# A change to a kernel

A Trainium2 kernel in raw Bass. Each change is traced through the code before it is run; then its result is given, and at the end why.

## The inputs

From the reference program:

~~~python
D_MODEL = 1024
BATCH = 1
SEQ = 256
DEPTH = 1
CHUNK = 64
D_MIX = D_MODEL
CONV_WIDTH = D_MIX // 2
CONV_GROUPS = 8
CONV_K = 3
HGRN_WIDTH = D_MIX - CONV_WIDTH
HGRN_HEADS = 4
HGRN_DK = HGRN_WIDTH // HGRN_HEADS
HGRN_DV = HGRN_WIDTH // HGRN_HEADS
N_PROJ_SLOTS = 7
PROJ_WIDTH = 3 * CONV_WIDTH + 4 * HGRN_WIDTH
MEM_LEN = 256
XATTN_HEADS = 4
XATTN_HEAD_DIM = D_MODEL // XATTN_HEADS
N_GROUPS = 4
EXPERTS_PER_GROUP = 4
N_EXPERTS = N_GROUPS * EXPERTS_PER_GROUP
TOPK_IN_GROUP = 2
D_EXPERT = D_MODEL // 2
EPS = 1e-6
D_RNN = 1344
LRU_BLOCKS = 4
LRU_BLOCK_W = D_RNN // LRU_BLOCKS
CONV_W = 4
LRU_C = 8.0
N_HEADS = 16
HEAD_DIM = 64
N_KV_GROUPS = 4
HEADS_PER_GROUP = N_HEADS // N_KV_GROUPS
CMP_BLOCK = 32
CMP_STRIDE = 16
SEL_BLOCK = 64
N_SELECT = 16
WINDOW = 512
PHI_HIDDEN = 256
Q_BLOCK = 32
SEL_FORCED = 1e4
NEG_INF = -1e30
REL_BUCKETS = 32
REL_MAX_DIST = 128
D_FF = 4 * D_MODEL
NORM_EPS = 1e-6
Q_W = N_HEADS * HEAD_DIM
KV_W = N_KV_GROUPS * HEAD_DIM
def setup_inputs(seed=0):
    out = dict(first_inputs(seed))
    for name, value in second_inputs(seed + 1).items():
        if name != "x":
            out[name + "_2"] = value
    return out
def setup_inputs(seed=0):
    import zlib
    import numpy as np
    out = dict(_drawn_inputs(seed))
    spreads = {}
    factors = {'hgrn_norm': 3.069,
     'xattn_norm': 8.0,
     'mem_norm': 8.0,
     'b_group': 59.445,
     'b_expert': 24.98,
     'gate_a_b_2': 8.0,
     'gate_x_b_2': 5.295,
     'phi_k_pe_2': 8.0,
     'phi_v_pe_2': 3.624,
     'q_norm_2': 8.0,
     'kc_norm_2': 8.0,
     'ks_norm_2': 8.0,
     'kw_norm_2': 8.0,
     'ffn_norm': 5.204}
    for name, (base, spread) in spreads.items():
        noise = np.random.default_rng([zlib.crc32(name.encode()), seed]).standard_normal(out[name].shape)
        drawn = base * np.exp(spread * noise) if base else spread * noise
        out[name] = __import__('jax').numpy.asarray(drawn.astype(out[name].dtype))
    for name, factor in factors.items():
        out[name] = (out[name] * factor).astype(out[name].dtype)
    return out
~~~

## The kernel

This version passes the check below. Parts that the changes do not touch are left out, as marked.

~~~python
from contextlib import ExitStack
import numpy as np
import concourse.bass as bass
from concourse import mybir
F32 = mybir.dt.float32
F32R = mybir.dt.float32r
ALU = mybir.AluOpType
ACT = mybir.ActivationFunctionType
AX = mybir.AxisListType
EPS = 1e-6
SLOT = 2048
RING = 4
# ... lines 13 to 23 left out
    def add(name, js, parts=128, n=2048):
# ... lines 25 to 27 left out
        add(t, range(2 if t in ("hf", "hq", "hi", "hg", "cc", "cx", "cb") else 4))
# ... lines 29 to 85 left out
n_sq n_rs n_dg n_ev n_mu n_hi n_lo sw_hi sw sv_d sv_a sp ev_a ev_d x_add xf x4
hi_eo hg_f hg_k hg_ln hg_b hg_eb hg_kd0 hg_kd1 hg_kd hg_qe kdt hs_d hs_e hs_k hs_q hs_sm
ya_h ya hs_s os_q os_v os_r os_s os_o yb0 yb_h yb
xs_mx xs_e xs_p xt_a xt_d xo_c xo_h xo hh_h hh r_lg r_bi cmb oh pa og xn xn_h xn_l xg pt ht_h ht_l ht_p y_h y_l bi_t bc_z bl_h bl gn_c gn hr_q hr_r hr_v hr qn
# ... lines 90 to 92 left out
ACT_READS = ([("hf", 0), ("hf", 1), ("hq", 0), ("hq", 1), ("hi", 0), ("hi", 1)] + [("k", j) for j in range(4)]
             + [("v", j) for j in range(4)] + [("hg", 0), ("hg", 1), ("cc", 0), ("cc", 1)] + [("q", j) for j in range(4)]
             + [("silu", x_) for x_ in range(EXPERTS)] + [(t, i) for t in ("ksvs", "kwvw", "q2a", "q2b") for i in range(2)]
             + [("ug", 0), ("ug", 1), ("w1", 0), ("w1", 1)] + [("ug", j) for j in range(2, 6)]
             + [(t, j) for t in ("ga", "gb") for j in range(4)] + [(t, j) for t, j in RNN if t == "ur"] + [("min", j) for j in range(16)])
DVE_READS = ([("cx", 0), ("cx", 1), ("cb", 0), ("cb", 1)] + [("hid", x_) for x_ in range(EXPERTS)] + [("kcvc", 0), ("kcvc", 1)])
# ... lines 99 to 104 stand in the diff
             ("ur", 5), ("step", 0, 2), ("step", 1, 0), ("conv", 5), ("lru", 2), ("step", 0, 3), ("step", 1, 1), ("step", 0, 4), ("gates", 2),
             ("pb", 0), ("step", 1, 2), ("step", 2, 0), ("pbe", 0), ("lru", 3), ("step", 1, 3), ("step", 2, 1), ("step", 1, 4), ("gates", 3),
             ("pb", 1), ("step", 2, 2), ("step", 3, 0), ("pbe", 1), ("pb", 2), ("step", 2, 3), ("step", 3, 1), ("pbe", 2),
             ("pb", 3), ("step", 2, 4), ("step", 3, 2), ("pbe", 3), ("step", 3, 3), ("step", 3, 4),
             ("pa", 0), ("pa", 1), ("pae", 0), ("pa", 2), ("pa", 3), ("pae", 1), ("pa", 4), ("pa", 5), ("pae", 2), ("pa", 6), ("pa", 7), ("pae", 3)]
def build(nc, x, mem, cst, sml, bcon, fng, moe, weights, table, out):
    plan = unit_plan()
    at = {key: n for n, (key, _, _) in enumerate(plan)}
# ... lines 113 to 116 left out
    slots, before = [], []
    extra = range(at["up", 0], at["down", 2 * EXPERTS - 1] + 1)
    last = {}
    for n in range(len(plan)):
        allowed = range(RING + 2) if n in extra else range(RING)
        slot = min(allowed, key=lambda a: (last.get(a, -1), a))
        slots.append(slot)
        before.append(last.get(slot))
        last[slot] = n
    lows = {}
    for n, (key, _, _) in enumerate(plan):
# ... lines 128 to 132 left out
    with ExitStack() as ctx:
# ... lines 134 to 160 left out
        banks = [ctx.enter_context(nc.psum_tensor(f"bank{i}", [128, 512], F32)) for i in range(8)]
        def C(name):
            return Ct[:, c_at[name][0]:c_at[name][1]]
        def S(name):
            return St[:, s_at[name][0]:s_at[name][1]]
# ... lines 166 to 182 left out
        HF, HQ, KK, B_, EB, QE, KD = (room(1024).rearrange("p (h t) -> p h t", h=4) for _ in range(7))
        V_, VE, VO, KDT = (room(1024).rearrange("p (i f) -> p i f", i=2) for _ in range(4))
# ... lines 185 to 187 left out
        MEMX = room(2048).rearrange("p (i f) -> p i f", i=2)
        E_ = [room(1024) for _ in range(3)]
        ORH = room2(1024).re("p (h t) -> p h t", h=4)
# ... lines 191 to 193 left out
        SG = MEMX[:, 1, :].rearrange("p (h t) -> p h t", h=4)
        YA, OR, YAH = (at_word(area0 + a, 1024).re("p (h t) -> p h t", h=4) for a in (4096, 4096 + 2048, 4096 + 3072))
        SR = [E_[2][:, 0:512], E_[2][:, 512:1024], MEMX[:, 0, 0:512], MEMX[:, 0, 512:1024]]
        SR = [r.rearrange("p (h v) -> p h v", h=4) for r in SR]
        SM = [E_[hp][:, 0:512].rearrange("p (a t) -> p a t", t=128) for hp in range(2)]
        O2, RS = HQ, KD
# ... lines 200 to 263 left out
        BL = [BLP[:, 960 * p:960 * p + 960].re("p (i g c) -> p i g c", i=16, g=4) for p in range(2)]
# ... lines 265 to 293 left out
        cw2 = S("cw2")[0:112, :].rearrange("p (j c) -> p j c", j=4)
        cb2 = S("cb2")[0:112, :]
# ... lines 296 to 303 left out
        TURNS = [(0, X, S("g_mix"), XT, XH, False), (1, MEMX, S("g_mem"), MT, MTH, False), (2, X, S("g_xa"), XT, XH, False),
                 (3, X, S("g_ffn"), XT, XH, False), (4, X, gain2, XR, XRH, True), (4, X, gain2, XT, XH, False),
                 (5, X, S("g_mlp"), XT, XH, False)]
        SUMS = [0, 4, 8, 12, 16, 24]
        SCALES = [0, 2, 4, 6, 8, 12]
        bank_at, full = {}, {}
# ... lines 310 to 315 left out
                return spare[slots[n] - RING][0:parts, 0:w]
            return ring[0:parts, slots[n] * SLOT:slots[n] * SLOT + w]
        def head(h):
# ... lines 319 to 324 stand in the diff
        @block.tensor
        def _(e):
            rotation = [list(range(8)), 0]
            freed = {}
            done = Chain(s["pe_done"])
            begun, ended = set(), set()
            def let_go():
                begun.difference_update(ended)
                ended.clear()
            def take(key):
                order = [b for b in rotation[0]]
                while order[rotation[1] % len(order)] in begun:
                    rotation[1] += 1
                b = order[rotation[1] % len(order)]
                rotation[1] += 1
                bank_at[key] = b
                if b in freed:
                    e.wait_ge(s[freed[b][0]], freed[b][1])
                return b
# ... lines 344 to 347 left out
            def turn(q, a):
                _, src, _, _, _, back = TURNS[q]
                i, hf = a // 2, a % 2
                b = take(("turn", q, a))
                for j in range(4):
                    m = e.matmul(banks[b][:, j * 128:(j + 1) * 128], src[:, i, (4 * hf + j) * 128:(4 * hf + j + 1) * 128],
# ... lines 354 to 435 left out
            for j, c in ((1, 0), (1, 1)):
                proj_t("hf", j, c, 8, 128, XTT, "ev_a")
            for j in range(2):
                for c in range(2):
                    proj_t("hq", j, c, 8, 128, XTT, "ev_a")
# ... lines 441 to 448 left out
            def fill_kv(f):
                if f == 0:
                    wait_turn(1)
                if f < len(FILL_KV):
                    name, j, c = FILL_KV[f]
                    if name == "k":
                        proj_t("k", j, c, 8, 128, (MT, MTH), "ev_a")
# ... lines 456 to 459 left out
            for i in range(2):
                b = take(("kdt", i))
                e.wait_ge(s["hg_kd"], 1)
                for h in range(4):
# ... lines 464 to 531 stand in the diff
                e.wait_ge(s["x_add"], a + 1)
                turn(2, a)
            scale_row(2)
            for j in range(4):
                for c in range(2):
                    proj_t("q", j, c, 8, 128, XTT, "ev_a", turned=2 if (j, c) == (0, 0) else None)
            e.wait_ge(s["ev_a"], READ_AT["q", 3])
            for h in range(4):
                b = take(("xs", h))
# ... lines 541 to 544 left out
                full["xs", h] = done(m)
                freed[b] = ("xs_e", h + 1)
            for h in range(4):
                b = take(("xt", h))
# ... lines 549 to 552 left out
                full["xt", h] = done(m)
                freed[b] = ("xt_d" if h % 2 else "xt_a", h // 2 + 1)
            for h in range(4):
                b = take(("xo", h))
# ... lines 557 to 616 left out
            def turn_hidden(x_):
                b = take(("th", x_))
                e.wait_ge(s["ev_d"], READ_AT["hid", x_])
# ... lines 620 to 695 left out
            def dense_lhs(k, i):
                if k % 2 == 0 and i == 0:
                    e.wait_ge(s["hh"], k // 2 + 1)
# ... lines 699 to 765 left out
            e.wait_ge(s["ev_a"], READ_AT["w1", 1])
# ... lines 767 to 994 left out
        def _(e):
            own = Chain(s["c_act"])
            reads = [0]
            def read_out(key, instruction):
                reads[0] += 1
                assert READ_AT[key] == reads[0], key
                instruction.then_inc(s["ev_a"], 1)
            def high(n):
                if n < len(plan):
# ... lines 1004 to 1006 left out
                    e.activation(high_of(n).r, slot_of(n).f, ACT.Copy).then_inc(s["w_hi"], 1)
# ... lines 1008 to 1016 left out
            def turn_high(q):
                _, _, _, dst, dst_high, _ = TURNS[q]
                for p in range(4):
                    e.wait_ge(s["n_mu"], 4 * q + p + 1)
                    e.activation(dst_high[pair(p)].r, dst[pair(p)].f, ACT.Copy).then_inc(s["n_hi"], 1)
# ... lines 1022 to 1037 left out
            e.activation(SH.r, WS.f, ACT.Copy).then_inc(s["sw_hi"], 1)
# ... lines 1039 to 1069 left out
            def fill_kv(f):
                if 1 <= f <= len(FILL_KV):
# ... lines 1072 to 1074 left out
                    if name == "v" and j % 2 == 1:
# ... lines 1076 to 1079 left out
                        read_out(("v", j - 1 + c), e.activation(VM[:, c, (j // 2) * 512:(j // 2 + 1) * 512],
                                                                banks[bank_at["v", j - 1, c]][:, :], ACT.Copy))
# ... lines 1082 to 1085 left out
            for i in range(2):
                e.wait_ge(s["pe_done"], full["kdt", i])
                e.activation(KDT[:, i, :], banks[bank_at["kdt", i]][:, :], ACT.Copy).then_inc(s["kdt"], 1)
            for r in range(16):
                ev = E_[r % 3][:, 0:64 * (16 - r)].rearrange("p (a t) -> p a t", a=64)
                e.wait_ge(s["hs_d"], r + 1)
                e.activation(ev, ev, ACT.Exp).then_inc(s["hs_e"], 1)
                fill_kv(2 + r)
            def fill_mix(f):
                if f >= 1:
                    name, j, c = FILL_MIX[f - 1]
                    if c == 1 and name == "hg":
                        wait_unit((name, j))
                        read_out((name, j), e.activation(SG[pair(j)], banks[bank_at[name, j]][:, :].rearrange("p (j t) -> p j t", j=2), ACT.Silu))
                    if c == 1 and name == "cc":
                        copy_out((name, j), CC[pair(j)])
                    if c == 1 and name == "cb":
                        e.wait_ge(s["ev_d"], READ_AT["cb", j])
# ... lines 1104 to 1123 stand in the diff
            e.dma_start(MOE, moe).then_inc(s["l_g"], 16)
            for a in range(4):
                e.wait_ge(s["x_add"], a + 1)
                square(2, X, a)
# ... lines 1128 to 1138 left out
            for h in (0, 2):
                e.wait_ge(s["pe_done"], full["xt", h])
                e.activation(PT[:, :, h, :], banks[bank_at["xt", h]][:, :].rearrange("p (m t) -> p m t", m=2), ACT.Copy).then_inc(s["xt_a"], 1)
            for h in range(4):
                e.wait_ge(s["pe_done"], full["xo", h])
                e.activation(OT[pair(h)].f, banks[bank_at["xo", h]][:, :].rearrange("p (c t) -> p c t", c=2), ACT.Copy).then_inc(s["xo_c"], 1)
                e.wait_ge(s["xo_c"], h + 1)
                e.activation(OTH[pair(h)].r, OT[pair(h)].f, ACT.Copy).then_inc(s["xo_h"], 1)
# ... lines 1147 to 1154 left out
            e.activation(LGT[0:20, :], banks[bank_at["rl"]][0:20, 0:256], ACT.Copy).then_inc(s["r_lg"], 1)
            ahead(("gate", 0))
            e.wait_ge(s["xn"], 1)
            e.activation(XMH.r, XM.f, ACT.Copy).then_inc(s["xn_h"], 1)
# ... lines 1159 to 1169 left out
            for a in range(2):
                e.wait_ge(*((s["ht_p"], 1) if a == 0 else (s["ev_d"], READ_AT["hid", 0])))
                e.activation(HI[pair(a)].r, HH[pair(a)].f, ACT.Copy).then_inc(s["hh_h"], 1)
            def gathered(g):
                for c in range(2):
                    for half, dst in enumerate((XGH, XG)):
                        e.wait_ge(s["pe_done"], full["xg", g, c, half])
                        if g >= 2:
                            e.wait_ge(s["w_used"], at["up", 2 * last_of(g - 2) + 1] + 1)
                        e.activation(dst[g % 2].r[:, 4 * c:4 * c + 4, :], banks[bank_at["xg", g, c, half]][:, :].rearrange("p (c s) -> p c s", c=4),
                                     ACT.Copy).then_inc(s["xg"], 1)
            def hidden_high(x_):
# ... lines 1182 to 1184 left out
                e.activation(HTH[x_ % 2].r, banks[bank_at["th", x_]][:, :].rearrange("p (c s) -> p c s", c=4), ACT.Copy).then_inc(s["ht_h"], 1)
            def outcome_high(g):
# ... lines 1187 to 1189 left out
                for h in range(2):
                    e.activation(YEH.r[:, h, :], banks[bank_at["dn", g, h]][:, :], ACT.Copy).then_inc(s["y_h"], 1)
# ... lines 1192 to 1194 left out
            for x_ in range(1, EXPERTS):
# ... lines 1196 to 1201 left out
                if x_ >= 3:
                    e.wait_ge(s["ev_d"], READ_AT["hid", x_ - 2])
# ... lines 1204 to 1224 left out
            def block_high(p):
                e.wait_ge(s["ev_d"], READ_AT["kcvc", p])
                e.activation(BLH[:, 960 * p:960 * p + 960].r, BLP[:, 960 * p:960 * p + 960].f, ACT.Copy).then_inc(s["bl_h"], 1)
# ... lines 1228 to 1256 left out
            e.activation(GNT[0:48, :], banks[bank_at["gn"]][0:48, 0:256], ACT.Copy).then_inc(s["gn_c"], 1)
            e.wait_ge(s["ev_a"], READ_AT["q2b", 1])
            for i in range(2):
                if i == 1:
                    e.wait_ge(s["hr_r"], 1)
                e.activation(sqv[:, 0:1536], QK[:, i * 1536:(i + 1) * 1536], ACT.Square).then_inc(s["hr_q"], 1)
            e.wait_ge(s["hr_v"], 1)
            e.activation(hr, hr, ACT.Sqrt).then_inc(s["hr"], 1)
# ... lines 1265 to 1284 left out
            e.activation(KCN[0:15, :, 0, :], banks[b][0:15, 0:256].rearrange("p (g d) -> p g d", g=4), ACT.Copy).then_inc(s["kc_v"], 1)
            ahead(("ug", 3))
            gelu_out(3)
            for sg in range(4):
                e.wait_ge(s["pe_done"], full["kt", sg])
                e.activation(KT[:, sg // 2, 2 * (sg % 2):2 * (sg % 2) + 2, :], banks[bank_at["kt", sg]][:, :].rearrange("p (j t) -> p j t", j=2),
                             ACT.Copy, scale=S("kn")[:, sg // 2:sg // 2 + 1]).then_inc(s["kt"], 1)
# ... lines 1292 to 1297 left out
            for gh in range(2):
                e.wait_ge(s["pe_done"], full["pct", gh])
                e.activation(PCT[:, 2 * gh:2 * gh + 2, :], banks[bank_at["pct", gh]][:, :].rearrange("p (j t) -> p j t", j=2), ACT.Copy).then_inc(s["pct"], 1)
            def turned_p(g):
# ... lines 1302 to 1304 left out
                e.activation(PTb[g % 4][:, 0:256], banks[bank_at["at0", g // 2]][:, 256 * (g % 2):256 * (g % 2) + 256], ACT.Copy).then_inc(s["at_ta"], 1)
                e.wait_ge(s["pe_done"], full["at1", g])
                e.activation(PTb[g % 4][:, 256:768], banks[bank_at["at1", g]][:, :], ACT.Copy).then_inc(s["at_ta"], 1)
            for p in range(10):
# ... lines 1309 to 1327 left out
                if p >= 2:
                    e.wait_ge(s["pe_done"], full["ao", 2 * p - 3])
                    e.activation(YB.f[:, p - 2, :], banks[bank_at["ao", p - 2]][:, 256:512], ACT.Copy).then_inc(s["at_y"], 1)
            def lru_step(bk, step):
# ... lines 1332 to 1354 left out
                if step == 2:
                    e.wait_ge(s["lr_m"], bk + 1)
                    e.activation(M, M, ACT.Sqrt, scale=-1.0).then_inc(s["lr_sq"], 1)
                if step == 4:
                    xc = slice(3 * bk, 3 * bk + 3)
                    e.wait_ge(s["lr_gy"], bk + 1)
                    e.activation(GEH[:, xc, :].r, GE[:, xc, :].f, ACT.Copy).then_inc(s["gy_h"], 1)
            for what, *a in RNN_ORDER:
# ... lines 1363 to 1365 left out
                elif what == "conv":
# ... lines 1367 to 1378 left out
                    e.activation(XCH[pair(j)].r, XC[pair(j)].f, ACT.Copy).then_inc(s["xc_h"], 1)
                elif what == "ybs":
                    e.wait_ge(s["at_y"], 2 * j + 2)
                    e.activation(YBH[pair(j)].r, YB[pair(j)].f, ACT.Copy).then_inc(s["yb2_h"], 1)
                elif what == "step":
                    lru_step(*a)
                elif what == "pae":
                    e.wait_ge(s["mg2d"], j + 1)
                    e.activation(GAH[pair(j)].r, GA[pair(j)].f, ACT.Copy).then_inc(s["mg_h"], 1)
# ... lines 1388 to 1393 left out
            def relu_out(j, u):
# ... lines 1395 to 1400 left out
                e.activation(ZH[j % 3][pair(u)].r, Z[j % 3][pair(u)].f, ACT.Copy).then_inc(s["z_h"], 1)
# ... lines 1402 to 1416 left out
        def _(e):
            own = Chain(s["c_dve"])
            reads = [0]
            def after(k):
                e.wait_ge(s["c_dve"], k)
# ... lines 1422 to 1433 left out
            def low_of(value, value_high):
                return e.tensor_tensor(value.r, value.f, value_high.r.bitcast(F32), ALU.subtract)
            def spread_gain(q, a):
# ... lines 1437 to 1439 left out
                e.tensor_tensor(dst[tile_cut(hf, 1 - i if back else i)].f, banks[bank_at["turn", q, a]][:, :].rearrange("p (j t) -> p j t", j=4),
                                gain_of[:, 4 * hf:4 * hf + 4].unsqueeze(2).to_broadcast([128, 4, 128]), ALU.mult).then_inc(s["n_ev"], 1)
            def diagonal(q, i):
# ... lines 1443 to 1445 left out
                e.tensor_scalar(dg[2 * (q % 2) + i], C("rev") if back else ident, rows[r][k][5], None, ALU.mult).then_inc(s["n_dg"], 1)
# ... lines 1447 to 1452 left out
            def turn_low(q, p):
                _, _, _, dst, dst_high, _ = TURNS[q]
                e.wait_ge(s["n_hi"], 4 * q + p + 1)
                low_of(dst[pair(p)], dst_high[pair(p)]).then_inc(s["n_lo"], 1)
# ... lines 1457 to 1505 left out
            low_of(WS, SH).then_inc(s["sw"], 1)
# ... lines 1507 to 1523 left out
            e.wait_ge(s["ev_a"], READ_AT["hf", 1])
# ... lines 1525 to 1543 left out
            for i in range(2):
                e.wait_ge(s["ev_a"], READ_AT["hi", i])
                e.tensor_scalar(VE[:, i, :], V_[:, i, :], C("par")[:, 0:1], None, ALU.mult)
                e.tensor_scalar(VO[:, i, :], V_[:, i, :], C("par")[:, 1:2], None, ALU.mult).then_inc(s["hi_eo"], 1)
            normalise(1)
            e.wait_ge(s["hg_b"], 1)
            e.tensor_tensor(kd16, b16[:, :, 15:16].to_broadcast([128, 64, 16]), b16, ALU.subtract).then_inc(s["hg_kd0"], 1)
# ... lines 1551 to 1555 left out
            for r in range(16):
                n = 16 - r
                ev = E_[r % 3][:, 0:64 * n].rearrange("p (a t) -> p a t", a=64)
                if r >= 3:
                    e.wait_ge(s["pe_done"], full["sc", r - 3])
                e.tensor_tensor(ev, b16[:, :, r:16], b16[:, :, r:r + 1].to_broadcast([128, 64, n]), ALU.subtract).then_inc(s["hs_d"], 1)
                e.wait_ge(s["hs_e"], r + 1)
# ... lines 1563 to 1577 stand in the diff
                        read_out((name, p), e.tensor_tensor(U[:, 2 * p:2 * p + 2, 2:258], banks[bank_at[name, p]][:, :].rearrange("p (j t) -> p j t", j=2),
                                                            CC[pair(p)], ALU.mult))
                        e.wait_ge(s["ev_d"], READ_AT["cx", p])
                        after(k_pad)
                        for h in (2 * p, 2 * p + 1):
                            after(own(e.tensor_scalar(CV[:, h, :], U[:, h, 0:256], cw[:, h:h + 1], None, ALU.mult)))
                            after(own(e.scalar_tensor_tensor(out=CV[:, h, :], in0=U[:, h, 1:257], scalar=cw[:, 4 + h:5 + h], in1=CV[:, h, :],
                                                             op0=ALU.mult, op1=ALU.add)))
                            after(own(e.scalar_tensor_tensor(out=CV[:, h, :], in0=U[:, h, 2:258], scalar=cw[:, 8 + h:9 + h], in1=CV[:, h, :],
                                                             op0=ALU.mult, op1=ALU.add)))
                    if c == 1 and name == "cb":
                        wait_unit((name, p))
                        read_out((name, p), e.tensor_tensor(YA.f[pair(p)], banks[bank_at[name, p]][:, :].rearrange("p (j t) -> p j t", j=2),
                                                            CV[pair(p)], ALU.mult))
                        e.wait_ge(s["ya_h"], p + 1)
# ... lines 1593 to 1598 stand in the diff
                e.wait_ge(s["pe_done"], full["ds", j - 1])
                if j == 1:
                    e.tensor_copy(dst, banks[b][:, :].rearrange("p (h v) -> p h v", h=4)).then_inc(s["hs_s"], 1)
                else:
                    if j >= 5:
                        e.wait_ge(s["pe_done"], full["o", j - 4])
                    e.wait_ge(s["hg_eb"], 1)
                    e.wait_ge(s["hs_s"], j - 1)
                    for h in range(4):
# ... lines 1608 to 1635 stand in the diff
            for j in range(4):
                ahead(("q", j))
            for h in range(4):
                a = slice(2 * h, 2 * h + 2)
# ... lines 1640 to 1643 left out
                after(own(e.reciprocal(xri[:, a], xsm[:, a])))
# ... lines 1645 to 1650 left out
            for h in range(4):
                e.wait_ge(s["xo_h"], h + 1)
                low_of(OT[pair(h)], OTH[pair(h)]).then_inc(s["xo"], 1)
# ... lines 1654 to 1656 left out
            def b4(a):
                return a.unsqueeze(2).to_broadcast([128, 2, 4])
            def first_of(dst, n, src, most):
                eq, c = hits[:, n], hits[:, 3 + n]
                after(own(e.tensor_reduce(most, src, AX.X, ALU.max)))
                after(own(e.tensor_tensor(eq[:, :, 1:5], src, b4(most), ALU.is_equal)))
                after(own(e.tensor_tensor_scan(c.rearrange("p i n -> p (i n)"), seg, eq.rearrange("p i n -> p (i n)"), 0.0, ALU.mult, ALU.max)))
                return e.tensor_tensor(dst, c[:, :, 1:5], c[:, :, 0:4], ALU.subtract)
            def route_group():
                e.wait_ge(s["pe_done"], full["rt"])
                e.tensor_tensor(LG, banks[bank_at["rt"]][:, 0:40].rearrange("p (i n) -> p i n", i=2),
                                S("br").unsqueeze(1).to_broadcast([128, 2, 20]), ALU.add).then_inc(s["r_bi"], 1)
# ... lines 1669 to 1721 left out
            def hidden(x_):
                wait_unit(("up", 2 * x_ + 1))
                e.wait_ge(s["ev_a"], READ_AT["silu", x_])
# ... lines 1725 to 1742 left out
                    e.tensor_tensor(xs, banks[bank_at["add", 3 + g, a]][:, :], xs, ALU.add).then_inc(s["x_add"], 1)
# ... lines 1744 to 1753 left out
            low_of(XM, XMH).then_inc(s["xn_l"], 1)
# ... lines 1755 to 1759 left out
            e.wait_ge(s["ev_a"], READ_AT["silu", 0])
# ... lines 1761 to 1766 left out
            for a in range(2):
                e.wait_ge(s["hh_h"], a + 1)
                low_of(HH[pair(a)], HI[pair(a)]).then_inc(s["hh"], 1)
# ... lines 1770 to 1812 left out
            def blocks(p):
                wait_unit(("kcvc", p))
                o = banks[bank_at["kcvc", p]][:, :].rearrange("p (j t) -> p j t", j=2)
                for g in range(4):
                    for par in range(2):
                        lo, hi = 64 * (g % 2), 64 * par
                        src, dst = o[lo:lo + 64, g // 2, :], BL[p].f[hi:hi + 64, :, g, :]
# ... lines 1820 to 1825 left out
                low_of(BLP[:, 960 * p:960 * p + 960], BLH[:, 960 * p:960 * p + 960]).then_inc(s["bl"], 1)
# ... lines 1827 to 1848 left out
            e.reciprocal(hr, hs).then_inc(s["hr_v"], 1)
# ... lines 1850 to 1867 left out
            e.tensor_scalar(cs, cs, 1.0 / 64, EPS, ALU.mult, ALU.add).then_inc(s["kc_m"], 1)
            e.wait_ge(s["kc_p"], 1)
            e.tensor_tensor(KCN[0:15, :, 1, :], kr, cs.unsqueeze(2).to_broadcast([15, 4, 64]), ALU.mult)
            e.tensor_tensor(KCN[0:15, :, 2, :], kr, cs.unsqueeze(2).to_broadcast([15, 4, 64]), ALU.mult).then_inc(s["kc_n"], 1)
# ... lines 1872 to 1877 left out
            e.tensor_scalar(KCT.rearrange("p g c -> p (g c)"), banks[bank_at["kct"]][:, 0:60], S("kcn"), None, ALU.mult).then_inc(s["kct"], 1)
# ... lines 1879 to 1889 left out
            e.tensor_tensor(cf, cf, cm.unsqueeze(2).to_broadcast([128, 32, 15]), ALU.subtract).then_inc(s["cs_m"], 1)
# ... lines 1891 to 1909 left out
            for p in range(8):
                for h in (2 * p, 2 * p + 1):
# ... lines 1912 to 1915 left out
                    e.tensor_tensor(P0, banks[bank_at["as0", h]][:, 0:256].rearrange("p (s n) -> p s n", s=2),
                                    BI0[:, h, :].unsqueeze(1).to_broadcast([128, 2, 128]), ALU.add).then_inc(s["at_ev"], 1)
                    e.wait_ge(s["pe_done"], full["as1", h])
                    e.tensor_tensor(P1, banks[bank_at["as1", h]][:, :].rearrange("p (s n) -> p s n", s=2),
                                    BI1[:, h, :].unsqueeze(1).to_broadcast([128, 2, 256]), ALU.add).then_inc(s["at_ev"], 1)
# ... lines 1921 to 1931 left out
            def lru_step(bk, step):
# ... lines 1933 to 1943 left out
                if step == 4:
                    xc = slice(3 * bk, 3 * bk + 3)
                    e.wait_ge(s["gy_h"], bk + 1)
                    low_of(GE[:, xc, :], GEH[:, xc, :]).then_inc(s["gy"], 1)
            for what, *a in RNN_ORDER:
# ... lines 1949 to 1951 left out
                elif what == "conv":
                    e.wait_ge(s["ev_a"], READ_AT["ur", j])
# ... lines 1954 to 1962 left out
                    low_of(XC[pair(j)], XCH[pair(j)]).then_inc(s["xc"], 1)
                elif what == "ybs":
                    e.wait_ge(s["yb2_h"], j + 1)
                    low_of(YB[pair(j)], YBH[pair(j)]).then_inc(s["yb2"], 1)
                elif what == "step":
                    lru_step(*a)
                elif what == "pbe":
                    wait_unit(("pb", j))
                    e.wait_ge(s["ev_a"], READ_AT["gb", j])
                    e.scalar_tensor_tensor(out=GB[pair(j)], in0=GB[pair(j)], scalar=1.0, in1=banks[bank_at["pb", j]][:, :].rearrange("p (c t) -> p c t", c=2),
                                           op0=ALU.add, op1=ALU.mult).then_inc(s["gb_o"], 1)
                elif what == "pae":
                    wait_unit(("pa", 2 * j + 1))
                    e.wait_ge(s["ev_a"], READ_AT["ga", j])
# ... lines 1977 to 1979 left out
                    low_of(GA[pair(j)], GAH[pair(j)]).then_inc(s["mg"], 1)
# ... lines 1981 to 1983 left out
            def squared(j, u):
                e.wait_ge(s["ev_a"], READ_AT["min", 2 * j + u])
# ... lines 1986 to 1988 left out
                low_of(zz, ZH[j % 3][pair(u)]).then_inc(s["z"], 1)
# ... lines 1990 to 2009 left out
        def _(e):
# ... lines 2011 to 2015 left out
            half = C("nh")[:, 0:1]
            def scales(r):
                for i in range(2):
# ... lines 2019 to 2025 left out
                    e.tensor_tensor(t[5], t[5], half, ALU.pow).then_inc(s["n_rs"], 1)
            def scales_of_two(r):
                for i in range(2):
# ... lines 2029 to 2041 left out
                    e.tensor_tensor(t[5], t[5], half, ALU.pow).then_inc(s["n_rs"], 1)
                for i in range(2):
                    e.tensor_tensor(rows[r][i][4], rows[r][i][4], half, ALU.pow).then_inc(s["n_rs"], 1)
# ... lines 2045 to 2051 left out
            e.wait_ge(s["ev_a"], READ_AT["hq", 1])
            e.tensor_tensor(QE, EB, HQ, ALU.mult).then_inc(s["hg_qe"], 1)
            for r in range(16):
                ev = E_[r % 3][:, 0:64 * (16 - r)].rearrange("p (a t) -> p a t", a=64)
                e.wait_ge(s["hs_k"], r + 1)
                e.tensor_tensor(ev, ev, q16[:, :, r:16], ALU.mult).then_inc(s["hs_q"], 1)
# ... lines 2058 to 2063 left out
            e.tensor_tensor(cs, cs, C("nh")[0:15, 0:4], ALU.pow).then_inc(s["kc_p"], 1)
# ... lines 2065 to 2109 left out
        def _(e):
            e.dma_start(X[:, 1, :], x[:, 1, :]).then_inc(s["l_x1"], 16)
            e.dma_start(Ct[:, 0:CST_FIRST], cst[:, 0:CST_FIRST]).then_inc(s["l_c"], 16)
            for n, (key, parts, w) in enumerate(plan):
# ... lines 2114 to 2122 left out
                if name in ("gate", "up", "down") and j >= 32:
# ... lines 2124 to 2128 left out
                    src = weights[bass.ds(start, parts * w)].rearrange("(p f) -> p f", p=parts)
                else:
                    src = weights[offset_of[key]:offset_of[key] + parts * w].rearrange("(p f) -> p f", p=parts)
                e.dma_start(slot_of(n).f, src).then_inc(s[f"w{slots[n]}"], 16)
# ... lines 2133 to 2162 left out
    I = {k: _np.asarray(v) for k, v in inputs.items()}
# ... lines 2164 to 2260 left out
~~~

## The check

Each version is built for the chip and then run in the instruction-level simulator with its race detector on. The run must end, and the outputs must be finite and agree with the reference within bounds. A version can fail by a data race, a semaphore race, a deadlock, NaN or inf, wrong values, a read of memory that it has not written, or a refusal by the build. The simulator fills memory that was never written with NaN and refuses most reads of bytes that still belong to an earlier tile.

## Change 1, to the kernel above

~~~diff
--- before.py
+++ after.py
@@ -99,6 +99,7 @@
 READ_AT = {key: n + 1 for keys in (ACT_READS, DVE_READS) for n, key in enumerate(keys)}
 FILL_KV = [("k", j, c) for j in range(4) for c in range(2)] + [("v", 2 * j + u, i) for j in range(2) for u in range(2) for i in range(2)]
 FILL_MIX = [(t, j, c) for t in ("hg", "cc", "cx", "cb") for j in range(2) for c in range(2)]
+MIX_AT = {j: f + 1 for f, j in enumerate(j for j in range(1, 16) if j not in (4, 8, 12))}
 FILL_GATE = [(t, j, c) for t in ("ga", "gb") for j in range(4) for c in range(2)]
 RNN_ORDER = [("ur", 0), ("conv", 0), ("ur", 1), ("ybs", 0), ("conv", 1), ("ur", 2), ("ybs", 1), ("conv", 2), ("ur", 3), ("ybs", 2),
              ("conv", 3), ("lru", 0), ("ybs", 3), ("gates", 0), ("ur", 4), ("step", 0, 0), ("conv", 4), ("lru", 1), ("step", 0, 1), ("gates", 1),
@@ -319,6 +320,8 @@
             return 64 * (h % 2), h // 2, h // 4
         def tile_cut(c, i):
             return (slice(None), slice(4 * c, 4 * c + 4), slice(i * 128, (i + 1) * 128))
+        def half(i):
+            return slice(None), slice(0, 4), slice(128 * i, 128 * i + 128)
         def pair(p):
             return (slice(None), slice(2 * p, 2 * p + 2))
         block = ctx.enter_context(nc.Block())
@@ -464,68 +467,86 @@
                     m = e.transpose(banks[b][:, h * 128:(h + 1) * 128], KD[:, h, i * 128:(i + 1) * 128], ident)
                 full["kdt", i] = done(m)
                 freed[b] = ("kdt", i + 1)
-            sc = [take(("sc", hp)) for hp in range(2)]
+            sc = [take(("sc", i)) for i in range(2)]
             rotation[0] = [b for b in range(8) if b not in sc]
             for r in range(16):
                 n = 16 - r
-                ev = E_[r % 3][:, 0:64 * n].rearrange("p (a t) -> p a t", a=64)
+                ev = E_[r % 3][:, 0:64 * n].rearrange("p (h c t) -> p h c t", h=4, c=16)
                 fill_kv(2 + r)
                 e.wait_ge(s["hs_q"], r + 1)
-                for hp in range(2):
-                    o = banks[sc[hp]][:, :].rearrange("p (a t) -> p a t", t=16)[:, :, r:16]
-                    m = e.matmul(o, C("sel")[:, 15 - r:15 - r + 128], ev[:, 32 * hp:32 * hp + 32, :], start=r == 0, stop=r == 15)
+                for i in range(2):
+                    o = banks[sc[i]][:, :].rearrange("p (h c t) -> p h c t", h=4, c=8)[:, :, :, r:16]
+                    m = e.matmul(o, C("sel")[:, 15 - r:15 - r + 128], ev[:, :, 8 * i:8 * i + 8, :], start=r == 0, stop=r == 15)
                 full["sc", r] = done(m)
             def fill_mix(f):
                 name, j, c = FILL_MIX[f]
                 proj_t(name, j, c, 8, 128, XTT, "ev_a" if name in ("hg", "cc") else "ev_d")
             fill_mix(0)
             e.wait_ge(s["ev_a"], READ_AT["hi", 1])
-            for hp in range(2):
-                e.wait_ge(s["hs_sm"], hp + 1)
-                for hh in range(2):
-                    for i in range(2):
-                        h = 2 * hp + hh
-                        e.matmul(banks[sc[hp]][:, hh * 256 + i * 128:hh * 256 + (i + 1) * 128], V_[:, i, h * 128:(h + 1) * 128],
-                                 SM[hp][:, 2 * hh + i, :], start=hh == 0 and i == 0, stop=False, skip_group_check=True)
+            for i in range(2):
+                e.wait_ge(s["hs_sm"], i + 1)
+                for h in range(4):
+                    e.matmul(banks[sc[i]][:, h * 128:(h + 1) * 128], V_[:, i, h * 128:(h + 1) * 128], SM[i][:, h, :],
+                             start=h == 0, stop=False, skip_group_check=True)
             e.wait_ge(s["kdt"], 2)
             e.wait_ge(s["hi_eo"], 2)
-            def put_ds(j):
-                i, q, src = j // 8, (j % 8) // 2, VO if j % 2 else VE
-                b = take(("ds", j))
+            let_go()
+            for j in range(4):
+                take(("ds", j))
+            four = [bank_at["ds", j] for j in range(4)]
+            rotation[0] = [b for b in rotation[0] if b not in four]
+            def put_ds(*js):
                 for h in range(4):
-                    m = e.matmul(banks[b][:, h * 128:(h + 1) * 128], KDT[32 * q:32 * q + 32, i, h * 128:(h + 1) * 128],
-                                 src[32 * q:32 * q + 32, i, h * 128:(h + 1) * 128], start=True, stop=True)
-                full["ds", j] = done(m)
-                freed[b] = ("hs_s", j + 1)
-            put_ds(0)
+                    for j in js:
+                        i, q, src = j // 8, (j % 8) // 2, VO if j % 2 else VE
+                        bank_at["ds", j] = four[j % 4]
+                        if h == 0 and j >= 4:
+                            e.wait_ge(s["hs_s"], j - 3)
+                        m = e.matmul(banks[four[j % 4]][:, h * 128:(h + 1) * 128], KDT[32 * q:32 * q + 32, i, h * 128:(h + 1) * 128],
+                                     src[32 * q:32 * q + 32, i, h * 128:(h + 1) * 128], start=True, stop=True)
+                        if h == 3:
+                            full["ds", j] = done(m)
+            def sum_rows(i):
+                let_go()
+                b = take(("os", i))
+                e.wait_ge(s["os_q"], i + 1)
+                full["os", i] = done(e.matmul(banks[b][:, :].rearrange("p (h t) -> p h t", h=4), C("ones"), O2[half(i)], start=True, stop=True))
+                freed[b] = ("os_v", i + 1)
+            put_ds(0, 2)
+            put_ds(1, 3)
             for j in range(1, 16):
-                if j < 15:
-                    put_ds(j)
-                if j < 12:
-                    fill_mix(j)
+                if j in MIX_AT:
+                    fill_mix(MIX_AT[j])
                 e.wait_ge(s["hs_s"], j)
                 e.wait_ge(s["hg_qe"], 1)
+                i = j // 8
                 for h in range(4):
-                    c0 = (h % 2) * 256 + 16 * j
-                    m = e.matmul(banks[sc[h // 2]][:, c0:c0 + 16], SR[j % 4][:, h, :], QE[:, h, 16 * j:16 * j + 16],
-                                 start=False, stop=j == 15, skip_group_check=True)
+                    c0 = h * 128 + 16 * (j % 8)
+                    m = e.matmul(banks[sc[i]][:, c0:c0 + 16], SR[j % 4][:, h, :], QE[:, h, 16 * j:16 * j + 16],
+                                 start=False, stop=j % 8 == 7, skip_group_check=True)
                 full["o", j] = done(m)
-            fill_mix(12)
-            for hp in range(2):
-                b = take(("os", hp))
-                e.wait_ge(s["os_q"], hp + 1)
-                full["os", hp] = done(e.matmul(banks[b][:, :], C("ones"), O2[:, 2 * hp:2 * hp + 2, :], start=True, stop=True))
-                freed[b] = ("os_v", hp + 1)
-                freed[sc[hp]] = ("os_o", hp + 1)
-            for f in range(13, 16):
+                if j in (3, 4, 7, 8, 11):
+                    put_ds(j + 1, j + 3)
+                if j == 12:
+                    put_ds(13)
+                if j == 9:
+                    sum_rows(0)
+            for j in range(11, 15):
+                freed[four[j % 4]] = ("hs_s", j + 1)
+            rotation[0] = [b for b in range(8) if b not in sc]
+            fill_mix(13)
+            sum_rows(1)
+            for i in range(2):
+                freed[sc[i]] = ("os_o", i + 1)
+            for f in range(14, 16):
                 fill_mix(f)
             rotation[0] = list(range(8))
             def y_lhs(k, i):
                 cut = (slice(None), k % 4, slice(i * 128, (i + 1) * 128))
                 if k == 0 and i == 0:
                     e.wait_ge(s["ya"], 2)
-                if k == 4 and i == 0:
-                    e.wait_ge(s["yb"], 2)
+                if k == 4:
+                    e.wait_ge(s["yb"], i + 1)
                 return (YAH[cut], YA[cut]) if k < 4 else (ORH[cut], OR[cut])
             add_back(0, [("out", j) for j in range(4)], y_lhs)
             for a in range(4):
@@ -1104,20 +1125,32 @@
                         e.activation(YAH[pair(j)].r, YA[pair(j)].f, ACT.Copy).then_inc(s["ya_h"], 1)
                 if f < len(FILL_MIX) and FILL_MIX[f][2] == 0:
                     ahead(FILL_MIX[f][:2])
-            for f in range(12):
+            def squares_of_half(i):
+                e.wait_ge(s["pe_done"], full["o", 8 * i + 7])
+                e.activation(O2[half(i)], banks[bank_at["sc", i]][:, :].rearrange("p (h t) -> p h t", h=4), ACT.Square).then_inc(s["os_q"], 1)
+            def root_of_half(i):
+                e.wait_ge(s["os_r"], i + 1)
+                e.activation(RS[half(i)], RS[half(i)], ACT.Sqrt).then_inc(s["os_s"], 1)
+            def high_of_half(i):
+                e.wait_ge(s["yb0"], i + 1)
+                e.activation(ORH[half(i)].r, OR[half(i)].f, ACT.Copy).then_inc(s["yb_h"], 1)
+            for f in range(8):
                 fill_mix(f)
-            e.wait_ge(s["pe_done"], full["o", 15])
-            for hp in range(2):
-                e.activation(O2[pair(hp)], banks[bank_at["sc", hp]][:, :].rearrange("p (h t) -> p h t", h=2), ACT.Square).then_inc(s["os_q"], 1)
+            squares_of_half(0)
+            fill_mix(8)
+            fill_mix(9)
+            root_of_half(0)
+            fill_mix(10)
+            fill_mix(11)
+            high_of_half(0)
             fill_mix(12)
-            for hp in range(2):
-                e.wait_ge(s["os_r"], hp + 1)
-                e.activation(RS[pair(hp)], RS[pair(hp)], ACT.Sqrt).then_inc(s["os_s"], 1)
-            for f in range(13, 17):
-                fill_mix(f)
-            for hp in range(2):
-                e.wait_ge(s["yb0"], hp + 1)
-                e.activation(ORH[pair(hp)].r, OR[pair(hp)].f, ACT.Copy).then_inc(s["yb_h"], 1)
+            squares_of_half(1)
+            fill_mix(13)
+            root_of_half(1)
+            fill_mix(14)
+            fill_mix(15)
+            high_of_half(1)
+            fill_mix(16)
             for j in range(4):
                 ahead(("out", j))
             e.wait_ge(s["x_add"], 4)
@@ -1563,15 +1596,19 @@
                 e.tensor_tensor(ev, ev, k16[:, :, r:r + 1].to_broadcast([128, 64, n]), ALU.mult).then_inc(s["hs_k"], 1)
                 fill_kv(2 + r)
             e.wait_ge(s["pe_done"], full["sc", 15])
-            for hp in range(2):
-                e.tensor_tensor(SM[hp], banks[bank_at["sc", hp]][:, :].rearrange("p (a t) -> p a t", t=128),
+            for i in range(2):
+                e.tensor_tensor(SM[i], banks[bank_at["sc", i]][:, :].rearrange("p (a t) -> p a t", t=128),
                                 C("bdiag").unsqueeze(1).to_broadcast([128, 4, 128]), ALU.mult).then_inc(s["hs_sm"], 1)
             wait_unit(("v", 3))
             k_pad = own(e.memset(U[:, :, 0:2], 0.0))
             cw = S("cw")
+            gated = []
             def fill_mix(f):
                 if f >= 1:
                     name, p, c = FILL_MIX[f - 1]
+                    if c == 1 and name == "hg":
+                        e.wait_ge(s["ev_a"], READ_AT["hg", p])
+                        gated.append(own(e.tensor_tensor(SG[pair(p)], SG[pair(p)], S("hn")[:, 2 * p:2 * p + 2].unsqueeze(2).to_broadcast([128, 2, 256]), ALU.mult)))
                     if c == 1 and name == "cx":
                         wait_unit((name, p))
                         e.wait_ge(s["ev_a"], READ_AT["cc", p])
@@ -1593,6 +1630,23 @@
                         low_of(YA[pair(p)], YAH[pair(p)]).then_inc(s["ya"], 1)
                 if f < len(FILL_MIX) and FILL_MIX[f][2] == 0:
                     ahead(FILL_MIX[f][:2])
+            def gate_half(i):
+                e.wait_ge(s["pe_done"], full["o", 8 * i + 7])
+                after(gated[-1])
+                e.tensor_tensor(OR[half(i)].f, banks[bank_at["sc", i]][:, :].rearrange("p (h t) -> p h t", h=4), SG[half(i)], ALU.mult).then_inc(s["os_o"], 1)
+            def mean_of_half(i):
+                e.wait_ge(s["pe_done"], full["os", i])
+                e.tensor_scalar(RS[half(i)], banks[bank_at["os", i]][:, :].rearrange("p (h t) -> p h t", h=4), 1.0 / 128, EPS,
+                                ALU.mult, ALU.add).then_inc(s["os_v"], 1)
+                e.wait_ge(s["os_v"], i + 1)
+                e.reciprocal(RS[half(i)], RS[half(i)]).then_inc(s["os_r"], 1)
+            def scale_half(i):
+                e.wait_ge(s["os_s"], i + 1)
+                e.wait_ge(s["os_o"], i + 1)
+                e.tensor_tensor(OR[half(i)].f, OR[half(i)].f, RS[half(i)], ALU.mult).then_inc(s["yb0"], 1)
+            def low_of_half(i):
+                e.wait_ge(s["yb_h"], i + 1)
+                low_of(OR[half(i)], ORH[half(i)]).then_inc(s["yb"], 1)
             fill_mix(0)
             for j in range(1, 16):
                 dst, b = SR[j % 4], bank_at["ds", j - 1]
@@ -1608,28 +1662,24 @@
                         m = e.scalar_tensor_tensor(out=dst[:, h, :], in0=SR[(j - 1) % 4][:, h, :], scalar=EB[:, h, 16 * (j - 1) + 15:16 * (j - 1) + 16],
                                                    in1=banks[b][:, h * 128:(h + 1) * 128], op0=ALU.mult, op1=ALU.add)
                     m.then_inc(s["hs_s"], 1)
-                if j < 12:
-                    fill_mix(j)
-            fill_mix(12)
-            for hp in range(2):
-                e.wait_ge(s["pe_done"], full["os", hp])
-                e.tensor_scalar(RS[pair(hp)], banks[bank_at["os", hp]][:, :].rearrange("p (h t) -> p h t", h=2), 1.0 / 128, EPS,
-                                ALU.mult, ALU.add).then_inc(s["os_v"], 1)
-                e.wait_ge(s["os_v"], hp + 1)
-                e.reciprocal(RS[pair(hp)], RS[pair(hp)]).then_inc(s["os_r"], 1)
-            for f in range(13, 17):
-                fill_mix(f)
-            for hp in range(2):
-                e.wait_ge(s["os_s"], hp + 1)
-                for h in (2 * hp, 2 * hp + 1):
-                    m = e.scalar_tensor_tensor(out=OR.f[:, h, :], in0=banks[bank_at["sc", hp]][:, (h % 2) * 256:(h % 2) * 256 + 256],
-                                               scalar=S("hn")[:, h:h + 1], in1=RS[:, h, :], op0=ALU.mult, op1=ALU.mult)
-                m.then_inc(s["os_o"], 1)
-                e.wait_ge(s["os_o"], hp + 1)
-                e.wait_ge(s["ev_a"], READ_AT["hg", 1])
-                e.tensor_tensor(OR.f[pair(hp)], OR.f[pair(hp)], SG[pair(hp)], ALU.mult).then_inc(s["yb0"], 1)
-                e.wait_ge(s["yb_h"], hp + 1)
-                low_of(OR[pair(hp)], ORH[pair(hp)]).then_inc(s["yb"], 1)
+                if j in MIX_AT:
+                    fill_mix(MIX_AT[j])
+                if j == 8:
+                    gate_half(0)
+                if j == 10:
+                    mean_of_half(0)
+                if j == 12:
+                    scale_half(0)
+                if j == 13:
+                    low_of_half(0)
+            gate_half(1)
+            mean_of_half(1)
+            fill_mix(13)
+            fill_mix(14)
+            scale_half(1)
+            fill_mix(15)
+            low_of_half(1)
+            fill_mix(16)
             for j in range(4):
                 ahead(("out", j))
             add_and_turn(0, ("out", 3), 2)
~~~

### Trace

1. The diff in order:
   - `MIX_AT` spreads twelve fills over j=1..15.
   - `half(i)` cuts 128 token columns of all four heads.
   - PE: the `sc` banks are split by token half. `put_ds` uses four reserved banks, and `sum_rows` takes an `os` bank.
   - PE: `y_lhs` waits on `yb` once per half.
   - ACT: squares, root and high part are done per half, between fills.
   - DVE: `SM` is split by half, and `SG` is multiplied by `hn` inside `fill_mix`.
   - DVE: `gate_half`, `mean_of_half`, `scale_half` and `low_of_half` replace the tail. The buffers are `OR`, `RS` (= `KD`), `O2` (= `HQ`), `SG` and `ORH`.

2. `MIX_AT` maps 1,2,3→1,2,3; 5,6,7→4,5,6; 9,10,11→7,8,9; 13,14,15→10,11,12. PE adds fill 0 before the loop and 13, 14, 15 after it. ACT and DVE run 0 through 16. No fill is lost or repeated.

3. Are the shapes right? `ev` has 64·n columns as (h=4, c=16, t=n), and the slice `8 * i:8 * i + 8` gives [128,4,8,n]. The output is a bank seen as 4·8·16 = 512, cut to `r:16`. Both match. `SM[i]` is [128,4,128], indexed by head, and is paired with `V_[:, i, ...]`. The `start=h == 0` matmul clears the bank's bits and the next three heads overwrite disjoint columns, as the Trainium skill's PSUM page states. For j=9 the output columns are h·128+16 in `sc[1]`, which is chunk 1 of half 1. The layout holds.

4. Can the `ds` order stall?
   - The first four are 0,2,1,3. Then j=3 puts 4,6 (waits `hs_s` 1,3), j=4 puts 5,7 (2,4), and j=7 puts 8,10 (5,7).
   - j=8 puts 9,11 (6,8), j=11 puts 12,14 (9,11), and j=12 puts 13 (10). Each value is at or below the `hs_s` already awaited.
   - DVE trip 5 needs ds 4, issued at PE j=3. Trip 9 needs ds 8 from j=7, trip 14 needs ds 13 from j=12, and trip 15 needs ds 14 from j=11.
   - `SR[j % 4]` is still guarded by `full["o", j - 4]`. The recurrence closes.

5. Does the first half's norm chain form a cycle? `squares_of_half(0)` waits for o 7. PE at j=9 waits for `os_q` 1 and issues `os` 0. DVE trip 10 raises `os_v` and `os_r`, ACT takes the root, and DVE trip 12 scales. ACT then makes the high part, and DVE trip 13 makes the low part. PE fill 10 at j=13 needs ACT fill 6, which precedes the root, and not the high part. DVE fill 10 precedes `low_of_half(0)`. No cycle is visible.

6. Could `sum_rows(1)` pick the bank of `cb` 0? It calls `let_go()` just after fill 13, and DVE reads `cb` 0 only in fill 14, after `mean_of_half(1)`. If that bank came up, PE would wait for `ev_d` while DVE waits for `full["os", 1]`. The choice depends on `rotation[1]`, whose earlier counts are in omitted lines. The possibility stays open, with no evidence that the index lands there.

7. Is `SG` ready? ACT writes `hg` p with `read_out`, and DVE waits `READ_AT["hg", p]` before the in-place multiply. The second multiply happens in fill 4 at trip 5. `after(gated[-1])` at trip 8 therefore covers both, as the `c_dve` chain is cumulative. Closed.

8. Who reads `sc[0]` when it is finished? ACT has `e.wait_ge(s["pe_done"], full["o", 8 * i + 7])`, then a Square from `banks[bank_at["sc", i]]`. DVE has the same wait plus `after(gated[-1])`, then a `tensor_tensor` from the same bank into `OR`. Does anything order them?
   - `os_q` is awaited only by PE in the printed lines, and `gate_half` waits for neither `os_q` nor `full["os", i]`. ACT's Square does not wait for `os_o`.
   - `gated[-1]` marks an event before trip 8 and says nothing about the Square.
   - In the removed code DVE read `sc` only after `os_s`, which followed `os_r`, `full["os", hp]` and `os_q`. The Square was therefore complete. That chain went with the removed block.
   - Both reads cover 128 partitions and 512 columns. The Trainium skill's PSUM page says ACT and DVE accesses to one bank and quadrant collide, reads against reads included.
   - For i=1 the pattern repeats: both engines are released by o 15, and `gate_half(1)` precedes `mean_of_half(1)`. The pair is unordered in both halves.

9. Do the new lifetimes of `OR` and `RS` overlap in memory? `OR` sits at `area0 + 6144`. Seven rooms of 1024 words from `HF` put `KD` at offset 6144 if `area0` is the base of `HF`. Then `gate_half` would write `OR` and `mean_of_half` would overwrite it through `RS`, with no wait on `os_o`. The old product wrote `OR` from `RS` element by element and would tolerate that. The line defining `area0` is left out, so this remains a suspicion that supports a race or wrong values.

10. Are the later waits sufficient? `scale_half` waits for `os_s` and `os_o`. `high_of_half` waits for `yb0`, `low_of_half` for `yb_h`, and PE for `yb` i+1 per token half. `O2` over `HQ` is free: PE waited for `hg_qe` and `hs_q` before o 7. `freed[sc[i]] = ("os_o", i + 1)` covers DVE's read, and PE's own `os_q` wait covers ACT's. These close.

11. The fault best shown by printed lines is step 8: ACT's Square and DVE's gate product read one PSUM bank on the same release with no wait between them. It holds in both halves. Behind it come the possible `OR`/`KD` overlay and the bank choice of step 6, both resting on hidden lines. The forecast is a race report for the bank. The doubt is whether the detector counts two reads.

Verdict before the run: it fails with a data race (chance of passing: 38 in 100).

### Result

The version failed with a data race.

~~~text
PsumBankConflict: PSUM bank conflict (core 0): DVE READ(bank3) and the earlier Activation READ(bank3) both use PSUM bank 3, partitions 0-31, and nothing orders them: the earlier instruction is Activation instruction #85 and engine DVE is only synchronized with Activation instructions through #84.
Prior Instruction I-8679 : ACT Activation wait:S[s_pe_done]>=46 out=[dt.float32@f14_75_set:[[1024, 128], [256, 4], [1, 128]]] in=[dt.float32@bank3_set:[[512, 128], [1, 512]], 0, 1, 0] func=ActivationFunctionType.Square  update:S[s_os_q]++1
Current Instruction I-10485 : DVE TensorTensor wait:S[s_c_dve]>=12 out=[dt.float32@f32_111_set:[[1024, 128], [256, 4], [1, 128]]] in=[dt.float32@bank3_set:[[512, 128], [1, 512]], dt.float32@f26_99_set+1024:[[2048, 128], [256, 4], [1, 128]]] op=AluOpType.mult  update:S[s_os_o]++1
~~~

## Trying a fix

Step 8 found this: the earlier read of bank3, I-8679 (Activation #85, updating `os_q`), is the Square of `squares_of_half`; I-10485 is the product of `gate_half`, updating `os_o`. DVE knows Activation only through #84, so it lacks a wait on `os_q`.

~~~diff
--- before.py
+++ after.py
@@ -1634,4 +1634,5 @@
                 e.wait_ge(s["pe_done"], full["o", 8 * i + 7])
                 after(gated[-1])
+                e.wait_ge(s["os_q"], i + 1)
                 e.tensor_tensor(OR[half(i)].f, banks[bank_at["sc", i]][:, :].rearrange("p (h t) -> p h t", h=4), SG[half(i)], ALU.mult).then_inc(s["os_o"], 1)
             def mean_of_half(i):
~~~

The wait for `i + 1` puts each gate product after the Square of its half, so both banks are covered. ACT reaches square 0 after fill 7 and square 1 after fill 12; neither needs a result of the waiting `gate_half`, so no new cycle shows. What the first fault may have hidden remains: the likely bank choice of `sum_rows(1)` and the possible overlay of `OR` and `RS`, both resting on left-out lines. Chance of passing: 80 in 100.

The patched version deadlocked.

~~~text
DeadlockException: Deadlock detected!
simulate(): machine quiescent with 13 timeline(s) still parked — deadlock:
  Core 0: DVE waits for PE, PE waits for DVE.
  Core 0: DVE is stuck at I-10597 (TensorScalarPtr, kernel.py:1640): s_pe_done (Sem123) is 62 and must be >= 63. PE I-1494 (Matmult, kernel.py:513) would add 1, but comes 1 instruction after I-1493, where PE is stuck; 233 more instructions would add to it.
  Core 0: PE is stuck at I-1493 (EventSemaphore, just before kernel.py:513): s_ev_d (Sem140) is 2 and must be >= 3. DVE I-10601 (TensorTensor, kernel.py:1627) would add 1, but comes 2 instructions after I-10597, where DVE is stuck; 23 more instructions would add to it.
  Core 0: ACT is stuck at I-8698 (A
~~~

### A second try, on top of the first

The first fault is gone: no bank conflict is reported, and the deadlock it hid is step 6's. PE stops at `s_ev_d`, 2 of 3, one instruction before the matmul that raises `s_pe_done` to 63. `DVE_READS` counts `cx` 0, `cx` 1, then `cb` 0, so `take(("os", 1))` drew the bank of `cb` 0. DVE waits for 63 in `mean_of_half(1)`, while its third read is in `fill_mix(14)`, just after. The change put that read behind the mean. ACT's line is cut. DVE must read `cb` 0 first. ACT's `fill_mix(14)` must also precede `root_of_half(1)`, since DVE's fill waits for `ya_h`. Moving both fills keeps the bank choices; skipping `let_go()` would shift them and rest on left-out lines.

~~~diff
--- before.py
+++ after.py
@@ -1147,6 +1147,6 @@
             squares_of_half(1)
             fill_mix(13)
+            fill_mix(14)
             root_of_half(1)
-            fill_mix(14)
             fill_mix(15)
             high_of_half(1)
@@ -1675,7 +1675,7 @@
                     low_of_half(0)
             gate_half(1)
-            mean_of_half(1)
             fill_mix(13)
             fill_mix(14)
+            mean_of_half(1)
             scale_half(1)
             fill_mix(15)
~~~

PE finishes fill 13 before `sum_rows(1)`, so both fills 14 can run, raise `ev_d` to 3 and release the bank. The product of `cb` 0 still follows `gate_half(1)`, hence o 15, so `YA` is written no earlier than that. The `ahead` of `cb` 1 likely waits on nothing later than PE's fill 13. The `OR` and `RS` overlay went unreported for half 0, which speaks against it; wrong values later remain possible. Chance of passing: 82 in 100.

The patched version passed the check.

The run confirms the `os_q` wait and the two moves together; neither move was tested alone, and the patched version was not run on a chip. It cures both faults, and gives up running half 1's mean and root ahead of the `cb` 0 product. "The change put that read behind the mean" is false: the removed lines already had it there; the change moved PE's fill 13 ahead of that take and added a `let_go()` between them.

## Why change 1 failed

The deciding rule is in the Trainium skill's PSUM page: ACT and DVE may not access one bank and quadrant at once, reads against reads included. Before the change, the wait on `os_s` put DVE's read after the Square. A chip would be harmed if the two overlap: `PSUM_COLLISION`, status 1004, and mostly wrong read data.

The second rule is that a take must not wait for a read which its reader performs only after the result of that take. The old PE order took both `os` banks between the two halves of `cb` 0, when its bank was likely still in `begun`. The change finished that unit and called `let_go()` first, so nothing kept the bank out of the choice.

The trace in hindsight. Step 8 decided the first failure, with the true cause, the lost chain and the read-read rule. The result settles step 11's doubt: the checker does count two reads. Step 6 foresaw the second fault and rightly left it open, since the rotation counts are left out; the run after the first try shows that the index did land there. Step 9's overlay of `OR` and `KD` rested on the left-out `area0`. The patched version keeps `mean_of_half` without an `os_o` wait and gives right values, so harmful overlap is refuted.

To carry over. When a change leaves ACT and DVE both accessing the same quadrant of one PSUM bank, reads included, check that waits order the two accesses, directly or through another engine. A shared wait on the matmul does not order them, and the removed tail may have supplied that order indirectly. When a bank is let go before its reader has run, check too that the reader does not first wait for the next user of that bank.
